# A change to a kernel

A Trainium2 kernel in raw Bass. Each change is traced through the code before it is run; then its result is given, and at the end why.

## The inputs

From the reference program:

~~~python
D_MODEL = 1024
BATCH = 1
SEQ = 256
DEPTH = 2
DEC_BATCH = 8
DEC_SEQ = 8
PAST_LEN = 256
PAGE_SIZE = 128
N_MIXERS = 2
N_ATTN_LAYERS = (DEPTH + 1) // 2
N_RET_LAYERS = DEPTH // 2
ATTN_HEADS = 16
ATTN_HEAD_DIM = 64
ATTN_WIDTH = ATTN_HEADS * ATTN_HEAD_DIM
IDX_HEADS = 8
IDX_DIM = 64
IDX_TOPK_MAX = 256
Q_BLOCK = 128
ROPE_THETA = 10000.0
ATTN_IN = 3 * ATTN_WIDTH + IDX_HEADS * IDX_DIM + IDX_DIM + IDX_HEADS
RET_HEADS = 4
RET_QK_DIM = D_MODEL // RET_HEADS
RET_V_DIM = 2 * D_MODEL // RET_HEADS
RET_CHUNK = 128
RET_IN = 2 * RET_HEADS * RET_QK_DIM + 2 * RET_HEADS * RET_V_DIM
N_EXPERTS = 16
N_GROUPS = 4
EXPERTS_PER_GROUP = N_EXPERTS // N_GROUPS
TOPK_EXPERTS = 2
EXPERT_DIM = D_MODEL // 2
DEEPNORM_ALPHA = (2 * DEPTH) ** 0.25
DEEPNORM_BETA = (8 * DEPTH) ** -0.25
LN_EPS = 1e-5
kernel_name = "hybrid_dsa_retention_moe_step"
F32 = jnp.float32
_drawn_inputs = setup_inputs
def setup_inputs(seed: int = 0) -> dict:
    key = jax.random.key(seed)
    ks = jax.random.split(key, 24)
    n_pages = PAST_LEN // PAGE_SIZE
    used = DEC_BATCH * n_pages
    pool = used + used // 4
    def nrm(k, shape, scale):
        return jax.random.normal(k, shape, F32) * scale
    return {
        'x_prompt': nrm(ks[0], (BATCH, SEQ, D_MODEL), 1.0),
        'x_sample': nrm(ks[1], (DEC_BATCH, DEC_SEQ, D_MODEL), 1.0),
        'cache_k': nrm(ks[2], (N_ATTN_LAYERS, pool, PAGE_SIZE, ATTN_HEADS, ATTN_HEAD_DIM), 1.0),
        'cache_v': nrm(ks[3], (N_ATTN_LAYERS, pool, PAGE_SIZE, ATTN_HEADS, ATTN_HEAD_DIM), 1.0),
        'cache_idx_k': nrm(ks[4], (N_ATTN_LAYERS, pool, PAGE_SIZE, IDX_DIM), 1.0),
        'state_ret': nrm(ks[5], (N_RET_LAYERS, DEC_BATCH, RET_HEADS, RET_QK_DIM, RET_V_DIM), 0.3),
        'page_table': jax.random.permutation(ks[6], pool)[:used].reshape(DEC_BATCH, n_pages).astype(jnp.int32),
        'w_in_attn': nrm(ks[7], (N_ATTN_LAYERS, D_MODEL, ATTN_IN), D_MODEL ** -0.5),
        'w_out_attn': nrm(ks[8], (N_ATTN_LAYERS, ATTN_WIDTH, D_MODEL), ATTN_WIDTH ** -0.5 * DEEPNORM_BETA),
        'w_in_ret': nrm(ks[9], (N_RET_LAYERS, D_MODEL, RET_IN), D_MODEL ** -0.5),
        'ret_norm_gain': 1.0 + nrm(ks[10], (N_RET_LAYERS, RET_HEADS * RET_V_DIM), 0.02),
        'w_out_ret': nrm(ks[11], (N_RET_LAYERS, RET_HEADS * RET_V_DIM, D_MODEL), (RET_HEADS * RET_V_DIM) ** -0.5 * DEEPNORM_BETA),
        'w_router': nrm(ks[12], (D_MODEL, N_EXPERTS), D_MODEL ** -0.5),
        'b_router': nrm(ks[13], (N_EXPERTS,), 0.01),
        'w_exp_gate': nrm(ks[14], (DEPTH, N_EXPERTS, D_MODEL, EXPERT_DIM), D_MODEL ** -0.5),
        'w_exp_up': nrm(ks[15], (DEPTH, N_EXPERTS, D_MODEL, EXPERT_DIM), D_MODEL ** -0.5),
        'w_exp_down': nrm(ks[16], (DEPTH, N_EXPERTS, EXPERT_DIM, D_MODEL), EXPERT_DIM ** -0.5 * DEEPNORM_BETA),
        'ln_gain': 1.0 + nrm(ks[17], (DEPTH, 2, D_MODEL), 0.02),
        'ln_bias': nrm(ks[18], (DEPTH, 2, D_MODEL), 0.02),
    }
def setup_inputs(seed=0):
    import zlib
    import numpy as np
    out = dict(_drawn_inputs(seed))
    spreads = {}
    factors = {'ret_norm_gain': 5.353}
    for name, (base, spread) in spreads.items():
        noise = np.random.default_rng([zlib.crc32(name.encode()), seed]).standard_normal(out[name].shape)
        drawn = base * np.exp(spread * noise) if base else spread * noise
        out[name] = __import__('jax').numpy.asarray(drawn.astype(out[name].dtype))
    for name, factor in factors.items():
        out[name] = (out[name] * factor).astype(out[name].dtype)
    return out
~~~

## The kernel

This version passes the check below. Parts that the changes do not touch are left out, as marked.

~~~python
from contextlib import ExitStack
import numpy as np
import concourse.bass as bass
from concourse import mybir
ALU = mybir.AluOpType
ACT = mybir.ActivationFunctionType
AX = mybir.AxisListType.X
F32 = mybir.dt.float32
F32R = mybir.dt.float32r
I32 = mybir.dt.int32
D = 1024
KC = D // 128
PROMPT, NSEQ, DSEQ = 256, 8, 8
SAMPLE = NSEQ * DSEQ
TOK = PROMPT + SAMPLE
ROWS = [128, 128, 64]
PAST, PAGE = 256, 128
HEADS, HD = 16, 64
# ... lines 19 to 21 left out
RH, RQ, RV = 4, 256, 512
NE, NGRP, EPG, ED = 16, 4, 4, 512
# ... lines 24 to 26 left out
BIG = 2.0 ** 120
TAKEN = -(2.0 ** 125)
W_KW = ID + IH
NRING, SLOT = 6, 4096
# ... lines 31 to 38 stand in the diff
    def load(key, s):
        place[key], before[key], held[s] = s, held.get(s), key
    def rounded(key, s):
        high[key], high_before[key], held[s] = s, held.get(s), key
    for n, u in enumerate(IN_ORDER):
# ... lines 44 to 51 left out
    for s, where in enumerate((1, 2, 0, 5, 4, 3, 1, 2)):
        load(("cache", s), where)
    load(("out", 0), 0)
    load(("out", 1), 5)
    for j in range(6):
        load(("moe0", j), j)
        held[j] = ("moe0", 3 * NE - 6 * (1 + (j < 2)) + j)
# ... lines 59 to 71 stand in the diff
        load(("moe1", j), j)
    return place, before, high, high_before
PLACE, BEFORE, HIGH, HIGH_BEFORE = plan_slots()
PARTED = [("in", u) for u in IN_ORDER] + [("rin", n) for n in range(12)] + [("rout", n) for n in range(4)]
WIDE = 256 + 2 * SAMPLE
LOW_X = KC * WIDE
# ... lines 78 to 87 left out
def last_product(unit):
    kind, u = unit
    if kind in ("moe0", "moe1"):
        p, what = u // 6, u % 6 // 2
# ... lines 92 to 97 stand in the diff
        use[key] = (bank, count[bank])
        count[bank] += 1
    def turn(name):
        for t in range(3):
# ... lines 102 to 174 left out
    moe(0)
    turn("x2")
    for n in range(8):
        for t in range(3):
# ... lines 179 to 203 stand in the diff
    turn("x3")
    moe(1)
    return use
USE = psum_uses()
# ... lines 208 to 214 stand in the diff
    pos = np.concatenate([np.arange(PROMPT), PAST + np.arange(SAMPLE) % DSEQ, np.zeros(64, int)])
    pos = pos.reshape(3, 128)
    def rope(d):
        inv = f(10000.0) ** (-np.arange(0, d, 2, dtype=f) / f(d))
        ang = pos.astype(f)[:, :, None] * inv[None, None, :]
        t = np.stack([np.cos(ang), np.sin(ang)], 2)
# ... lines 221 to 223 left out
    c = {"ident": np.eye(128), "tri": (i[:, None] < i[None, :]), "iota": np.tile(np.arange(TOK), (128, 1)),
         "first16": np.tile(NE - np.arange(NE), (128, 1)), "first4": np.tile(NGRP - np.arange(NGRP), (128, 1)),
# ... lines 226 to 248 left out
    inseq = (t64[None, :] // DSEQ == t64[:, None] // DSEQ)[:, None, :]
    sd[:64] = np.where((d8 >= 0) & inseq, np.exp(d8 * lg[None, :, None]) * ks, 0)
    c["sdecay"] = sd.reshape(128, -1)
    qd = np.exp((np.arange(DSEQ) + 1)[None, None, :] * lg[:, None, None]).repeat(2, 1)
    c["qdecay"] = np.tile(qd.reshape(1, -1), (128, 1))
# ... lines 254 to 260 stand in the diff
def nth(key, p):
    if isinstance(p, int):
        return USE[key(p)]
    (b, n1), (_, n2) = USE[key(1)], USE[key(2)]
    assert all(USE[key(i)] == (b, n1 + (i - 1) * (n2 - n1)) for i in range(1, NE // 2 - 1))
# ... lines 266 to 269 left out
    (b, n1), (_, n2) = USE[key(1)], USE[key(2)]
    assert all(USE[key(i)] == (b, n1 + (i - 1) * (n2 - n1)) for i in range(1, NE // 4))
    return b, g * (n2 - n1) + (2 * n1 - n2)
def columns(view, names):
    out, at = {}, 0
# ... lines 275 to 280 left out
        self.eng, self.sem, self.n = eng, sem, 0
# ... lines 282 to 285 left out
def build(nc, A, O):
    with ExitStack() as ctx:
        def sb(name, width, dt=F32, rows=128):
            return ctx.enter_context(nc.sbuf_tensor(name, [rows, width], dt))
        def sem(name):
            return ctx.enter_context(nc.semaphore(name))
        as_parts = {}
        def sb_with_parts(name, width):
            at = -(-nc.sbuf_base // 32) * 32
# ... lines 295 to 306 left out
        epst = sb("epst", 1)
# ... lines 308 to 311 left out
        ARENA = 22030
        narrow = nc.alloc_sbuf_tensor_at("narrow_parts", [128, KC * W_KW], F32R, offset=-(-nc.sbuf_base // 32) * 32)
        arena = sb_with_parts("arena", ARENA)
        bank = [ctx.enter_context(nc.psum_tensor(f"bank{b}", [128, 512], F32)) for b in range(8)]
# ... lines 316 to 325 left out
        at = [0]
# ... lines 327 to 351 left out
        at[0] = here + 3072
# ... lines 353 to 389 left out
        RC = columns(part(sum(RET_C.values()), 0), RET_C)
        at[0] = max(at[0], 2 * D)
        v = part(3 * RH * RV).rearrange("p (t h n) -> p t h n", t=3, h=RH)
        kt_flat = part(3 * D)
        kt = kt_flat.rearrange("p (t h d) -> p t h d", t=3, h=RH)
# ... lines 395 to 399 left out
        rst = part(3 * 20).rearrange("p (t j) -> p t j", t=3)
        innS = part(RH * 64).rearrange("p (h i) -> p h i", h=RH)
        at_kd = at[0]
        kd = part(D).rearrange("p (h d) -> p h d", h=RH)
        st_out = part(1024).rearrange("p (b n) -> p b n", b=2)
        here = at[0]
# ... lines 406 to 411 stand in the diff
        QM = part(RH * 2 * NSEQ * 32, here).rearrange("p (x s t) -> p x s t", x=RH * 2, s=NSEQ)
        bank_full = [sem(f"bank_full{b}") for b in range(8)]
        bank_free = [sem(f"bank_free{b}") for b in range(8)]
        landed = [sem(f"landed{i}") for i in range(NRING)]
        state_stored = [sem(f"state_stored{s}") for s in range(NSEQ)]
        dve_step, act_step = sem("dve_step"), sem("act_step")
        x_in, com_in, attn_c_in, ret_c_in = sem("x_in"), sem("com_in"), sem("attn_c_in"), sem("ret_c_in")
        router_in, gain_in, pages_in = sem("router_in"), sem("gain_in"), sem("pages_in")
        ln_in = [sem(f"ln_in{j}") for j in range(4)]
        ik_in = sem("ik_in")
        bro_in = sem("bro_in")
        zeroed = sem("zeroed")
        e_used, re_used = sem("e_used"), sem("re_used")
        r_ready, rk_ready = sem("r_ready"), sem("rk_ready")
        tile_stored = [sem(f"tile_stored{t}") for t in range(3)]
        v_stored, y_stored = sem("v_stored"), sem("y_stored")
        relu_used, qib_ready, bias_ready = sem("relu_used"), sem("qib_ready"), sem("bias_ready")
        qb_ready, new_kt = sem("qb_ready"), sem("new_kt")
        max_s, exp_s, p_s, o2_s = sem("max_s"), sem("exp_s"), sem("p_s"), sem("o2_s")
        max_ready, exp_ready, p_ready = sem("max_ready"), sem("exp_ready"), sem("p_ready")
        var_ready, std_ready, x_ready, y_begun = sem("var_ready"), sem("std_ready"), sem("x_ready"), sem("y_begun")
        logit_max, logit_exp, chosen_ready, most_ready = (sem("logit_max"), sem("logit_exp"), sem("chosen_ready"),
                                                          sem("most_ready"))
        oh_ready, g_ready = sem("oh_ready"), sem("g_ready")
        x_rounded, x_rest = sem("x_rounded"), sem("x_rest")
        over = [{e: sem(f"over_{e}{L}") for e in ("gate", "up", "down", "pe", "act", "dve")} for L in range(2)]
# ... lines 438 to 443 stand in the diff
        extra_landed = [sem("extra_landed0"), sem("extra_landed1")]
        ys_high, oht_ready = sem("ys_high"), sem("oht_ready")
        half_ready, silu_ready = sem("half_ready"), sem("silu_ready")
        NIN = len(IN_ORDER)
        block = ctx.enter_context(nc.Block())
        NPAIR = NE // 2
        def wait_full(eng, *key):
            b, n = USE[key]
            eng.wait_ge(bank_full[b], n + 1)
            return bank[b]
        def wait_emptied(eng, *key):
            b, n = USE[key]
            eng.wait_ge(bank_free[b], n + 1)
        def freed(key):
            return bank_free[USE[key][0]]
# ... lines 459 to 477 left out
        def weights(key):
            at = LOW_X if key == ("in", 7) else 0
            return slot(PLACE[key])[:, at:at + KC * width_of(key)].rearrange("p (k n) -> p k n", k=KC)
        def rounded(key):
            if key == ("in", 7):
                return narrow[:, :].rearrange("p (k n) -> p k n", k=KC)
            return single(slot(HIGH[key]).rearrange("p (k n) -> p k n", k=KC))
        def wait_landed(eng, key):
            eng.wait_ge(landed[PLACE[key]], LANDED[key])
        def wait_let_go(eng, key):
            if key and key[0] == "state":
                eng.wait_ge(state_stored[key[1]], 16)
            elif key and key[0] == "rout" and key[1] % 2 == 0:
# ... lines 491 to 496 stand in the diff
                return cols, roT[:, 4 * n:4 * n + 4, cols]
            return slice(320, 384), rlow[n][:, :, 256:320]
        def high_part(act, d):
            key = PARTED[d]
            wait_landed(act, key)
            wait_let_go(act, HIGH_BEFORE[key])
            for k in ([slice(0, 4), slice(4, 8)] if d == 0 else [slice(0, 8)]):
                act.activation(rounded(key)[:, k], weights(key)[:, k], ACT.Copy).then_inc(high_ready, 1)
        def low_part(dve, d):
            key = PARTED[d]
            dve.wait_ge(high_ready, d + 2)
            dve.tensor_tensor(single(weights(key)), weights(key), rounded(key), ALU.subtract).then_inc(low_ready, 1)
# ... lines 509 to 519 left out
        def expert_load(sp, L, j, p, parity=0):
# ... lines 521 to 551 left out
        def overflow_loads(sp, L):
# ... lines 553 to 558 left out
            wait_full(sp, "gate", L, NPAIR - 1)
# ... lines 560 to 562 left out
        def _(sp):
            sp.dma_start(pages[0:1, :], A["page_table"].rearrange("s g -> (s g)").rearrange("(o s) -> o s", o=1)).then_inc(pages_in, 16)
            for t in range(3):
                sp.dma_start(X[0:ROWS[t], t, :], token_rows(A["x_p"], A["x_s"], t)).then_inc(x_in, 16)
            for kind, u in STREAM:
# ... lines 568 to 574 stand in the diff
                        if L == 0:
                            overflow_loads(sp, L)
                    continue
                wait_let_go(sp, BEFORE[kind, u])
                where = PLACE[kind, u]
# ... lines 580 to 591 left out
        def _(pool):
# ... lines 593 to 612 left out
            for n in (4, 5):
                for t in range(3):
                    pool.wait_ge(r_ready, 3 * n + t + 1)
                    pool.dma_start(token_rows(O["k_p"], O["k_s"], t)[:, (n - 4) * 512:(n - 3) * 512],
                                   R[0:ROWS[t], t, :]).then_inc(tile_stored[t], 16)
            for t in range(3):
                wait_emptied(pool, "in", 7, t)
                pool.dma_start(token_rows(O["v_p"], O["v_s"], t), V[0:ROWS[t], t, :]).then_inc(v_stored, 16)
# ... lines 621 to 623 left out
            pool.wait_ge(v_stored, 3 * 16)
            pool.wait_ge(x_ready, 3)
            ln_load(1)
# ... lines 627 to 641 stand in the diff
            for t in range(3):
                pool.wait_ge(x_ready, 9 + t + 1)
                pool.dma_start(token_rows(O["y_p"], O["y_s"], t), X[0:ROWS[t], t, :]).then_inc(y_stored, 16)
            for t in range(3):
                pool.wait_ge(tile_stored[t], 3 * 16)
            for b in range(2):
                pool.wait_ge(sto_stored[b], RH * 16)
# ... lines 649 to 651 left out
        def wait_expert_landed(eng, L, j, p, parity, half):
# ... lines 653 to 661 left out
        def experts_pe(pe, L, fill, full):
# ... lines 663 to 693 left out
            def scatter(q, key_p, tiles=range(6)):
                for j in tiles:
# ... lines 696 to 699 left out
                    to, half = single(OHT[:, t * 128:t * 128 + r]), slice(h * 512, (h + 1) * 512)
# ... lines 701 to 811 left out
        def _(pe):
            def fill(key):
                b, n = USE[key]
                if n:
                    pe.wait_ge(bank_free[b], n)
                return bank[b]
            def full(key):
                return bank_full[USE[key][0]]
# ... lines 820 to 848 left out
            def project(ps, t, x, w, width=512, start=True, stop=True, halfway=None, of=(0, 1)):
                r = ROWS[t]
                for k in range(KC):
                    if k == KC // 2 and halfway:
                        halfway()
                    if len(w) == 1:
                        pairs = [(0, 0)]
                    else:
                        pairs = [(0, 0), (0, 1), (1, 0)] if t < 2 else [(1, 0), (1, 1)]
                        pairs = [(a, c) for a, c in pairs if c in of]
                    for i, (a, c) in enumerate(pairs):
                        at = dict(start=(start and k == i == 0), stop=(stop and k == KC - 1 and i == len(pairs) - 1))
                        if t < 2 or len(w) == 2:
                            last = pe.matmul(ps[:, 0:width], x(t, a, k), w[c][:, k, 0:width], **at)
                        else:
                            for j in range(2):
                                last = pe.matmul(ps[64 * j:64 * j + 64, 0:256], x(t, a, k), w[c][:, k, 256 * j:256 * j + 256], **at)
                return last
            def parts(key):
                return [rounded(key), single(weights(key))]
            def x_parts(t, part, k):
# ... lines 870 to 957 left out
            for n in range(16):
# ... lines 959 to 968 left out
                for j in range(2):
                    head = 2 * (2 * cc + j) + par
# ... lines 971 to 979 left out
            for s in range(NSEQ + 1):
# ... lines 981 to 998 left out
                if s < NSEQ:
# ... lines 1000 to 1005 left out
                    for i in range(2):
                        for g in range(4):
                            c, own = 2 * g + i, slice(32 * g, 32 * g + 32)
# ... lines 1009 to 1059 left out
            for t in range(3):
                for n in range(4):
                    wait_emptied(pe, "rturn", n, t)
                for n in range(4, 8):
                    wait_emptied(pe, "rin", n, t)
            ps = fill(("sinner",))
            for h in range(RH):
                for c in range(2):
# ... lines 1068 to 1078 stand in the diff
                wait_landed(pe, ("state", s))
                st = weights(("state", s))
                for c in range(2):
                    for h in range(RH):
                        last = pe.matmul(so[g][32 * h:32 * h + 32, :], QM[:, 2 * h + c, s, :], st[:, 2 * h + c, :],
# ... lines 1084 to 1096 stand in the diff
                for c in range(2):
                    last = pe.matmul(ps[:, 256:384], rkT[:, 2 * h + c, 128:256], rqT[:, 2 * h + c, 128:256], start=(c == 0), stop=(c == 1))
                last.then_inc(full(("inner", h)), 1)
                if h == 0:
                    pe.wait_ge(kd_ready, 1)
                for c in range(2):
                    ps = fill(("rstate", h, c))
                    for t in range(2):
                        last = pe.matmul(ps[:, :], kt[:, t, h, c * 128:(c + 1) * 128], v[:, t, h, :], start=(t == 0), stop=(t == 1))
                    last.then_inc(full(("rstate", h, c)), 1)
                wait_emptied(pe, "inner", h)
                ps = fill(("ro", h, 0))
                pe.matmul(ps[:, :], inn[:, 0:128], v[:, 0, h, :], start=True, stop=True).then_inc(full(("ro", h, 0)), 1)
# ... lines 1110 to 1128 stand in the diff
                    if u == 0 and kh == 1:
                        for t in range(3):
                            turn_o(3, t)
                    pe.wait_ge(low_ready, NIN + 12 + 2 * u + kh)
# ... lines 1133 to 1204 left out
        def _(act):
            step = Chain(act, act_step)
            def copy(out, in_):
                return act.activation(out, in_, ACT.Copy)
# ... lines 1209 to 1219 left out
            def staged(key, t, out, func=ACT.Copy, width=512):
                ps = wait_full(act, *key)
                if t < 2:
                    act.activation(out[:, 0:width], ps[:, 0:width], func).then_inc(freed(key), 1)
                    return
                copy(out[0:64, 0:width], ps[0:64, 0:width]).then_inc(half_ready, 1)
                if func != ACT.Copy:
                    wait_emptied(act, *key)
                    act.activation(out[0:64, 0:width], out[0:64, 0:width], func).then_inc(silu_ready, 1)
# ... lines 1229 to 1287 left out
            for n in range(16 + 2):
# ... lines 1289 to 1293 left out
                if n < 16:
# ... lines 1295 to 1297 left out
                    for j in range(2):
                        last = act.activation(P[:, n % 3, j * nk:(j + 1) * nk], P[:, n % 3, j * nk:(j + 1) * nk], ACT.Exp,
                                              bias=small[:, c + 2 + j:c + 3 + j], scale=HD ** -0.5, accum_out=small[:, c + 4 + j:c + 5 + j])
# ... lines 1301 to 1307 left out
            for s in range(NSEQ + 1):
# ... lines 1309 to 1315 left out
                if s:
# ... lines 1317 to 1319 left out
                    copy(PT[0:64, b % 2, 256:384], ps[0:64, 256:384]).then_inc(freed(("pturn_s", b)), 1)
                if s < NSEQ:
# ... lines 1322 to 1324 left out
                    act.activation(P[:, s % 2, 0:KEYS], ps[:, 0:KEYS], ACT.Exp, bias=small[:, c + 1:c + 2], scale=HD ** -0.5,
                                   accum_out=small[:, c + 2:c + 3]).then_inc(freed(("sattn", s)), 1)
            norm_act(act, 0)
            turned("x1")
            experts_act(act, 0)
# ... lines 1330 to 1338 stand in the diff
                        if k >= 2:
                            act.wait_ge(re_used, k - 1)
                        staged(("rin", n, t), t, RE[:, k % 2, :])
                    else:
                        staged(("rin", n, t), t, v[:, t, n - 4, :])
                    if 0 < n <= 4:
                        i, r = n - 1, ROWS[t]
# ... lines 1346 to 1391 stand in the diff
            turned("x3")
            experts_act(act, 1)
            norm_act(act, 3)
        def bass_step(a, start, count, stride, width):
            part, _ = a.ap[0], a.ap[1]
            return bass.AP(a.tensor, a.offset + start, [list(part), [stride, count], [1, width]])
        def experts_dve(dve, L, step):
# ... lines 1399 to 1500 left out
            def pair(p, parity, group, first=False, final=False):
# ... lines 1502 to 1524 left out
                for h in range(2):
                    ps, free = nth_full(lambda x, h=h: ("down", L, x, h), p)
                    dve.wait_ge(ys_high, p * 2 + (2 * NPAIR * L + h + 1))
                    half = slice(h * 512, (h + 1) * 512)
# ... lines 1529 to 1571 left out
        def _(dve):
# ... lines 1573 to 1590 left out
            def fold(count, key, out, width=512):
                dve.wait_ge(half_ready, count)
                ps, out = bank[USE[key][0]], out[0:64, 0:width]
                dve.tensor_tensor(out, out, ps[64:128, 0:width], ALU.add).then_inc(freed(key), 1)
# ... lines 1595 to 1652 left out
            for qt in range(2):
                nk = 128 * (qt + 1)
                for cc in range(2):
                    for par in range(2):
                        wait_emptied(dve, "index", qt, cc, par)
                        for j in range(2):
                            head = 2 * (2 * cc + j) + par
# ... lines 1660 to 1707 left out
            def scale(n):
# ... lines 1709 to 1775 left out
            def norm(L, k):
                j = 2 * L + k
                def summed(t, u):
                    r = ROWS[t]
                    ps = wait_full(dve, "proj", L, t, u)
                    parts = [(u * 512, 512, 0)] if t < 2 or L else [(u * 512, 256, 0), (u * 512 + 256, 256, 64)]
# ... lines 1782 to 1849 left out
            dve.tensor_tensor(kp, kp, RC["kdecay"].unsqueeze(2).to_broadcast([128, 2 * RH, RQ]), ALU.mult).then_inc(kd_ready, 1)
# ... lines 1851 to 1854 left out
            dve.wait_ge(rk_ready, 12)
            step(dve.memset(QM, 0.0))
            decay = RC["qdecay"].rearrange("p (x q) -> p x q", x=2 * RH)
            for s in range(NSEQ):
                last = dve.tensor_tensor(QM[:, :, s, 8 * (s % 4):8 * (s % 4) + 8], rqT[:, :, PROMPT + 8 * s:PROMPT + 8 * s + 8],
# ... lines 1860 to 1894 stand in the diff
                   .then_inc(freed(("inner", h)), 1)
                for t in range(2):
                    ps = wait_full(dve, "ro", h, t)
                    step(dve.bn_stats(rst[:, t, 0:6], ps[:, :]))
                    last = dve.bn_aggr(rst[:, t, 12:14], rst[:, t, 0:6])
# ... lines 1900 to 1913 stand in the diff
                cols = gated_places(n, t)[0]
                if n == 2 and t == 0:
                    for c in range(2):
# ... lines 1917 to 1946 stand in the diff
            norm(1, 1)
INS = {"x_p": lambda a: a["x_prompt"].reshape(PROMPT, D), "x_s": lambda a: a["x_sample"].reshape(SAMPLE, D),
       **{n: (lambda a, n=n: a[n]) for n in ("cache_k", "cache_v", "cache_idx_k", "state_ret", "page_table", "w_in_attn",
# ... lines 1950 to 1969 left out
~~~

## The check

Each version is built for the chip and then run in the instruction-level simulator with its race detector on. The run must end, and the outputs must be finite and agree with the reference within bounds. A version can fail by a data race, a semaphore race, a deadlock, NaN or inf, wrong values, a read of memory that it has not written, or a refusal by the build. The simulator fills memory that was never written with NaN and refuses most reads of bytes that still belong to an earlier tile. The race detector takes semaphore waits and drains, with what follows from them, as order. Queue order serves between TensorE's matmuls and transposes, except in the row-tile case below; on another engine it does not order a compute instruction's write after an earlier compute instruction's read, whatever the distance. It also counts as data races, when nothing orders them, two engines on one PSUM bank and 32-partition quadrant, reads included; two matmuls from different row tiles of one tiling mode into one bank and quadrant; and two Pool instructions in which different Q7 cores both read or both write the same 16 partitions, the cores being counted from each operand's start partition. A wait on an engine's compute instruction covers its earlier compute instructions. Most reads of SBUF or PSUM bytes last written under another tensor's name are refused, padding included.

## Change 1, to the kernel above

~~~diff
--- before.py
+++ after.py
@@ -31,8 +31,9 @@
 IN_ORDER = (6, 7, 0, 1, 2, 3, 4, 5)
 STREAM = ([("in", u) for u in IN_ORDER] + [("cache", s) for s in range(NSEQ)]
           + [("out", u) for u in range(2)] + [("moe0", n) for n in range(3 * NE)]
-          + [("rin", u) for u in range(8)] + [("state", s) for s in range(NSEQ)]
-          + [("rin", u) for u in range(8, 12)] + [("rout", u) for u in range(4)]
+          + [("rin", u) for u in range(8)] + [("state", 0), ("rin", 8), ("state", 1), ("state", 2), ("state", 3)]
+          + [("rin", 9), ("state", 4), ("state", 5), ("state", 6), ("rin", 10), ("state", 7), ("rin", 11)]
+          + [("rout", u) for u in range(4)]
           + [("moe1", n) for n in range(3 * NE)])
 def plan_slots():
     place, before, high, high_before, held = {}, {}, {}, {}, {}
@@ -59,13 +60,17 @@
     for n in range(8):
         load(("rin", n), n % 3)
         rounded(("rin", n), 4 + n % 2)
-    for s, where in enumerate((2, 0, 1, 4, 5, 2, 0, 1)):
-        load(("state", s), where)
-    for n, where, copy_at in ((8, 4, 5), (9, 2, 0), (10, 1, 4), (11, 5, 2)):
-        load(("rin", n), where)
-        rounded(("rin", n), copy_at)
+    for s in range(3):
+        load(("state", s), (2, 1, 5)[s])
+    for n, s in ((8, 3), (9, 5), (10, 7)):
+        load(("rin", n), 0)
+        rounded(("rin", n), 4)
+        for i in range(s, min(s + 2, NSEQ)):
+            load(("state", i), (2, 1, 5)[i % 3])
+    load(("rin", 11), 5)
+    rounded(("rin", 11), 2)
     held[3] = ("rin", 11)
-    for n, where, copy_at in ((0, 0, 1), (1, 4, 5), (2, 2, 3), (3, 0, 1)):
+    for n, where, copy_at in ((0, 0, 4), (1, 1, 3), (2, 5, 2), (3, 0, 4)):
         load(("rout", n), where)
         rounded(("rout", n), copy_at)
     for j in range(6):
@@ -92,6 +97,7 @@
         return (("gate", "up", "down")[what], int(kind[3]), p) + ((1,) if what == 2 else ())
     return {"in": ("in", IN_ORDER.index(u) if kind == "in" else 0, 2), "cache": ("pv_s", u), "out": ("proj", 0, 2, u),
             "rin": ("rin", u, 2), "rout": ("proj", 1, 2, u // 2)}[kind]
+TURNS_O = [(0, 0), (0, 1), (1, 0), (1, 1), (0, 2), (1, 2)] + [(n, t) for n in (2, 3) for t in range(3)]
 def psum_uses():
     count, use = [0] * 8, {}
     def take(key, bank):
@@ -179,25 +185,35 @@
             take(("rin", n, t), (3 * n + t) % 4)
             if 0 < n <= 4:
                 take(("rturn", n - 1, t), 4 + (3 * n + t) % 2)
+    def state(s):
+        for j in range(8):
+            take(("update", s, j), ((5, 0, 1, 2) if s % 3 == 2 else (3, 4, 5, 2))[j % 4])
+    def head(h):
+        take(("inner", h), 0)
+        take(("rstate", h, 0), 1)
+        take(("rstate", h, 1), 2)
+        take(("ro", h, 0), 3)
+        take(("ro", h, 1), 4)
     take(("sinner",), 1)
     take(("so", 0), 6)
     take(("so", 1), 7)
-    for s in range(NSEQ):
-        for j in range(8):
-            take(("update", s, j), 2 + j % 4)
-    for h in range(RH):
-        take(("inner", h), 0)
-        take(("rstate", h, 0), 4)
-        take(("rstate", h, 1), 5)
-        take(("ro", h, 0), 2 if h % 2 == 0 else 6)
-        take(("ro", h, 1), 3 if h % 2 == 0 else 7)
+    head(0)
     for n in range(4):
-        for t in range(3):
-            take(("rin", 8 + n, t), (3 * n + t) % 4)
-            if n:
-                take(("oturn", n - 1, t), 4 + (3 * n + t) % 2)
-    for t in range(3):
-        take(("oturn", 3, t), (5, 7, 5)[t])
+        take(("rin", 8 + n, 0), 0)
+        if n < 3:
+            state(3 * n)
+        take(("rin", 8 + n, 1), 1)
+        if n == 2:
+            state(7)
+        take(("rin", 8 + n, 2), 2)
+        if n < 2:
+            state(3 * n + 1)
+        if n < 3:
+            head(n + 1)
+        if n < 2:
+            state(3 * n + 2)
+    for i, (n, t) in enumerate(TURNS_O):
+        take(("oturn", n, t), 5 + i % 3)
     for u in range(2):
         for t in range(3):
             take(("proj", 1, t, u), 2 * t + u)
@@ -208,7 +224,7 @@
 COMMON = {"ident": 128, "tri": 128, "iota": TOK, "first16": NE, "first4": NGRP, "valid": 3}
 ATTN_C = {"rope": 3 * 2 * 32, "causal": 512, "scausal": KEYS, "rep": 128, "ofseq": NSEQ,
           "wsel": NSEQ * 64, "hrep": 64, "hsel": 4}
-RET_C = {"rrope": 3 * 2 * 128, "decay": RH * 256, "sdecay": RH * 64, "qdecay": 2 * RH * DSEQ,
+RET_C = {"rrope": 3 * 2 * 128, "sdecay": RH * 64, "decay": RH * 256, "qdecay": 2 * RH * DSEQ,
          "kdecay": 2 * RH, "ksel": NSEQ * RH}
 def constants():
     f = np.float32
@@ -254,7 +270,7 @@
     kd = 255 - i[:, None, None] - 128 * np.arange(2)[None, :, None]
     c["kdecay"] = (np.exp(kd * lg[None, None, :]) * ks).reshape(128, -1)
     k8 = np.exp((DSEQ - 1 - i % DSEQ)[:, None, None] * lg[None, None, :]) * ks
-    c["ksel"] = np.where((i[:, None] // DSEQ == np.arange(NSEQ)[None, :])[:, :, None], k8, 0).reshape(128, -1)
+    c["ksel"] = np.where((i[:, None] % SAMPLE // DSEQ == np.arange(NSEQ)[None, :])[:, :, None], k8, 0).reshape(128, -1)
     pack = lambda names: np.concatenate([np.asarray(c[n], f).reshape(128, names[n]) for n in names], 1)
     return pack(COMMON), pack(ATTN_C), pack(RET_C)
 GAMMA8 = [float(np.exp(DSEQ * np.log(1.0 - 2.0 ** (-5.0 - h)))) for h in range(RH)]
@@ -406,6 +422,7 @@
         RE = part(1024).rearrange("p (b n) -> p b n", b=2)
         rropeA = part(512)
         RR = part(1024).rearrange("p (b n) -> p b n", b=2)
+        SG = [arena[:, 512:1024], arena[:, at[0] - 512:at[0]]]
         rlow = [kt_flat[:, n * 4 * WIDE:(n + 1) * 4 * WIDE] for n in range(2)]
         rlow += [arena[:, at_kd:at_kd + 4 * WIDE], arena[:, here + 1024:here + 1024 + 4 * WIDE]]
         rlow = [a.rearrange("p (c t) -> p c t", c=4) for a in rlow]
@@ -438,6 +455,7 @@
         sto_stored = [sem("sto_stored0"), sem("sto_stored1")]
         rvar, rstd, rnmr, o_ready = sem("rvar"), sem("rstd"), sem("rnmr"), sem("o_ready")
         qm_ready, kd_ready, go_ready = sem("qm_ready"), sem("kd_ready"), sem("go_ready")
+        twice_ready, sample_go = sem("twice_ready"), sem("sample_go")
         high_ready, low_ready, first_low_ready, x_high = (sem("high_ready"), sem("low_ready"), sem("first_low_ready"),
                                                           sem("x_high"))
         ro_high, ro_ready, rout_used = sem("ro_high"), sem("ro_ready"), sem("rout_used")
@@ -491,6 +509,13 @@
                 eng.wait_ge(rout_used, key[1] // 2 + 1)
             elif key:
                 wait_full(eng, *last_product(key))
+        def sample_gate(n):
+            if n < 2:
+                return arena[64 * n:64 * n + 64, 0:512]
+            return v[64:128, 2, n, :]
+        def update_of(j):
+            h, c = 2 * (j // 4) + j % 2, j // 2 % 2
+            return h, c, slice(64 * (j % 2), 64 * (j % 2) + 64)
         def gated_places(n, t):
             if t < 2:
                 cols = slice(t * 128, t * 128 + 128)
@@ -568,7 +593,7 @@
                 if kind in ("moe0", "moe1"):
                     if u == 0:
                         L = int(kind[3])
-                        for j in ((4, 3, 1, 2, 0, 5), (4, 5, 2, 3, 0, 1))[L]:
+                        for j in ((4, 3, 1, 2, 0, 5), (1, 3, 2, 5, 0, 4))[L]:
                             wait_let_go(sp, BEFORE[kind, j])
                             sp.dma_start(expert_slot(j), expert_weights(L, j // 2, j % 2)).then_inc(landed[j], 16)
                         expert_loads(sp, L)
@@ -627,15 +652,25 @@
             pool.wait_ge(x_ready, 6)
             pool.dma_start(arena[:, 0:sum(RET_C.values())], A["c_ret"]).then_inc(ret_c_in, 16)
             pool.dma_start(gain, A["ret_norm_gain"][0].rearrange("(c p) -> p c", p=128), allow_slow_non_contiguous=True).then_inc(gain_in, 16)
-            for s in range(NSEQ):
+            def store_state(s):
                 wait_emptied(pool, "update", s, 7)
                 pool.dma_start(O["state_s"][s].rearrange("h (c p) n -> p (h c) n", p=128),
                                weights(("state", s))).then_inc(state_stored[s], 16)
-            for n in range(2 * RH):
-                wait_emptied(pool, "rstate", n // 2, n % 2)
-                pool.dma_start(O["state_p"][n // 2, (n % 2) * 128:(n % 2 + 1) * 128, :], st_out[:, n % 2, :]).then_inc(sto_stored[n % 2], 16)
-            wait_emptied(pool, "inner", RH - 1)
-            pool.wait_ge(kd_ready, NSEQ + 1)
+            def store_prompt_state(h):
+                for c in range(2):
+                    wait_emptied(pool, "rstate", h, c)
+                    pool.dma_start(O["state_p"][h, c * 128:(c + 1) * 128, :], st_out[:, c, :]).then_inc(sto_stored[c], 16)
+            store_prompt_state(0)
+            for n in range(2):
+                store_state(3 * n)
+                store_state(3 * n + 1)
+                store_prompt_state(n + 1)
+                store_state(3 * n + 2)
+            store_state(6)
+            store_state(7)
+            store_prompt_state(3)
+            pool.wait_ge(go_ready, 8)
+            pool.wait_ge(sample_go, 4)
             ln_load(2)
             pool.wait_ge(x_ready, 9)
             ln_load(3)
@@ -1068,11 +1103,12 @@
                     last = pe.matmul(ps[0:64, h * 64:(h + 1) * 64], rkT[:, 2 * h + c, PROMPT:TOK], rqT[:, 2 * h + c, PROMPT:TOK],
                                      start=(c == 0), stop=(c == 1))
             last.then_inc(full(("sinner",)), 1)
-            wait_emptied(pe, "sinner")
-            pe.wait_ge(qm_ready, 1)
             so = [fill(("so", g)) for g in range(2)]
-            for s in range(NSEQ):
+            def state(s):
                 g = s // 4
+                if s == 0:
+                    wait_emptied(pe, "sinner")
+                    pe.wait_ge(qm_ready, 1)
                 if s % 4 == 0:
                     for h in range(RH):
                         pe.matmul(so[g][32 * h:32 * h + 32, :], innS[0:64, h, 32 * g:32 * g + 32], v[0:64, 2, h, :], start=True, stop=False)
@@ -1084,13 +1120,15 @@
                                          start=False, stop=(s % 4 == 3 and c == 1))
                 if s % 4 == 3:
                     last.then_inc(full(("so", g)), 1)
+                if s == 0:
+                    pe.wait_ge(twice_ready, 5)
                 pe.wait_ge(kd_ready, s + 2)
                 for j in range(8):
-                    h, c = j // 2, j % 2
+                    h, c, own = update_of(j)
                     ps = fill(("update", s, j))
-                    pe.matmul(ps[:, :], kd[0:64, h, c * 128:(c + 1) * 128], v[0:64, 2, h, :],
+                    pe.matmul(ps[:, :], kd[own, h, c * 128:(c + 1) * 128], v[own, 2, h, :],
                               start=True, stop=True).then_inc(full(("update", s, j)), 1)
-            for h in range(RH):
+            def head(h):
                 ps = fill(("inner", h))
                 for c in range(2):
                     pe.matmul(ps[:, 0:256], rkT[:, 2 * h + c, 0:128], rqT[:, 2 * h + c, 0:256], start=(c == 0), stop=(c == 1))
@@ -1110,19 +1148,39 @@
                 ps = fill(("ro", h, 1))
                 pe.matmul(ps[:, :], inn[:, 128:256], v[:, 0, h, :], start=True, stop=False)
                 pe.matmul(ps[:, :], inn[:, 256:384], v[:, 1, h, :], start=False, stop=True).then_inc(full(("ro", h, 1)), 1)
+            def gate(n, t):
+                if t == 0:
+                    pe.wait_ge(low_ready, NIN + 8 + n)
+                project(fill(("rin", 8 + n, t)), t, x_parts, parts(("rin", 8 + n))).then_inc(full(("rin", 8 + n, t)), 1)
             def turn_o(n, t):
-                pe.wait_ge(go_ready, 3 * n + t + 1)
+                if t < 2:
+                    pe.wait_ge(go_ready, 2 * n + t + 1)
+                else:
+                    pe.wait_ge(sample_go, n + 1)
                 ps = fill(("oturn", n, t))
                 r = ROWS[t]
                 for c in range(4):
                     last = pe.transpose(ps[:, c * 128:c * 128 + r], v[0:r, t, n, c * 128:(c + 1) * 128], ident[0:r, 0:r])
                 last.then_inc(full(("oturn", n, t)), 1)
-            for n in range(4):
-                pe.wait_ge(low_ready, NIN + 8 + n)
-                for t in range(3):
-                    project(fill(("rin", 8 + n, t)), t, x_parts, parts(("rin", 8 + n))).then_inc(full(("rin", 8 + n, t)), 1)
-                    if n:
-                        turn_o(n - 1, t)
+            head(0)
+            for n in range(3):
+                gate(n, 0)
+                state(3 * n)
+                gate(n, 1)
+                if n == 2:
+                    state(7)
+                gate(n, 2)
+                if n < 2:
+                    state(3 * n + 1)
+                head(n + 1)
+                if n < 2:
+                    state(3 * n + 2)
+            for t in range(3):
+                gate(3, t)
+                for i in (2 * t, 2 * t + 1):
+                    turn_o(*TURNS_O[i])
+            for t in range(3):
+                turn_o(2, t)
             for u in range(2):
                 banks = [fill(("proj", 1, t, u)) for t in range(3)]
                 for kh in range(2):
@@ -1330,9 +1388,10 @@
             high_part(act, NIN)
             norm_act(act, 1)
             turned("x2")
+            def twice(x):
+                copy(x[64:128], x[0:64]).then_inc(twice_ready, 1)
             for n in range(8):
-                if n < 7:
-                    high_part(act, NIN + n + 1)
+                high_part(act, NIN + n + 1)
                 for t in range(3):
                     k = 3 * n + t
                     if n < 4:
@@ -1346,46 +1405,78 @@
                         ps = wait_full(act, "rturn", i, t)
                         dst = (rqT if i < 2 else rkT)[:, 4 * (i % 2):4 * (i % 2) + 4, t * 128:t * 128 + r]
                         copy(dst, ps[:, :].rearrange("p (c t) -> p c t", c=4)[:, :, 0:r]).then_inc(freed(("rturn", i, t)), 1)
-            high_part(act, NIN + 8)
-            for g in range(2):
-                act.wait_ge(rvar, g + 1)
-                act.activation(rst[:, 2, 14:15], rst[:, 2, 13:14], ACT.Sqrt, bias=epst[:, 0:1]).then_inc(rstd, 1)
-                act.wait_ge(rnmr, g + 1)
-                for h in range(RH):
-                    ps = bank[USE["so", g][0]]
-                    o = 32 * h
-                    last = act.activation(v[32 * g:32 * g + 32, 2, h, :], ps[o:o + 32, :], ACT.Identity,
-                                          bias=rst[o:o + 32, 2, 16:17], scale=rst[o:o + 32, 2, 15:16])
-                last.then_inc(freed(("so", g)), 1)
-            for h in range(RH):
+                if n == 4:
+                    act.wait_ge(rk_ready, 12)
+                    twice(kt[:, 2, :, :])
+                if n > 4:
+                    wait_emptied(act, "rin", n - 1, 2)
+                    twice(v[:, 2, n - 5, :])
+            wait_emptied(act, "rin", 7, 2)
+            twice(v[:, 2, 3, :])
+            def deviation(rows, count):
+                act.wait_ge(rvar, count)
+                act.activation(rst[:, rows, 14:15], rst[:, rows, 13:14], ACT.Sqrt, bias=epst[:, 0:1]).then_inc(rstd, 1)
+                act.wait_ge(rnmr, count)
+            def head(h):
                 for c in range(2):
                     ps = wait_full(act, "rstate", h, c)
                     if h:
                         act.wait_ge(sto_stored[c], 16 * h)
                     copy(st_out[:, c, :], ps[:, :]).then_inc(freed(("rstate", h, c)), 1)
-                act.wait_ge(rvar, 2 + h + 1)
-                act.activation(rst[:, 0:2, 14:15], rst[:, 0:2, 13:14], ACT.Sqrt, bias=epst[:, 0:1]).then_inc(rstd, 1)
-                act.wait_ge(rnmr, 2 + h + 1)
+                if h:
+                    high_part(act, NIN + 8 + h)
+                deviation(slice(0, 2), h + 1)
                 for t in range(2):
                     ps = wait_full(act, "ro", h, t)
                     act.activation(v[:, t, h, :], ps[:, :], ACT.Identity, bias=rst[:, t, 16:17], scale=rst[:, t, 15:16])\
                        .then_inc(freed(("ro", h, t)), 1)
+            def sample_outputs():
+                for g in range(2):
+                    deviation(slice(2, 3), RH + g + 1)
+                    for h in range(RH):
+                        ps = bank[USE["so", g][0]]
+                        o = 32 * h
+                        last = act.activation(v[32 * g:32 * g + 32, 2, h, :], ps[o:o + 32, :], ACT.Identity,
+                                              bias=rst[o:o + 32, 2, 16:17], scale=rst[o:o + 32, 2, 15:16])
+                    last.then_inc(freed(("so", g)), 1)
+            def gate(n, t):
+                key = ("rin", 8 + n, t)
+                ps = wait_full(act, *key)
+                if t < 2:
+                    k = 2 * n + t
+                    if k >= 2:
+                        act.wait_ge(go_ready, k - 1)
+                    act.activation(SG[t], ps[:, :], ACT.Silu).then_inc(freed(key), 1)
+                    return
+                if n == 2:
+                    wait_full(act, "update", NSEQ - 1, 7)
+                copy(sample_gate(n), ps[0:64, :]).then_inc(half_ready, 1)
+                wait_emptied(act, *key)
+                act.activation(sample_gate(n), sample_gate(n), ACT.Silu).then_inc(silu_ready, 1)
             def round_gated(n, t):
                 wait_emptied(act, "oturn", n, t)
                 cols, high = gated_places(n, t)
                 copy(single(high), rlow[n][:, :, cols]).then_inc(ro_high, 1)
-            for n in range(4):
-                high_part(act, NIN + 9 + n)
+            wait_emptied(act, "sinner")
+            head(0)
+            for n in range(3):
                 for t in range(3):
-                    k = 3 * n + t
-                    if k >= 2:
-                        act.wait_ge(go_ready, k - 1)
-                    staged(("rin", 8 + n, t), t, RE[:, k % 2, :], func=ACT.Silu)
-                    if n:
-                        round_gated(n - 1, t)
+                    gate(n, t)
+                head(n + 1)
+            sample_outputs()
+            gate(3, 0)
+            high_part(act, NIN + 12)
+            for i in (0, 1):
+                round_gated(*TURNS_O[i])
+            gate(3, 1)
+            for i in (2, 3):
+                round_gated(*TURNS_O[i])
+            gate(3, 2)
+            for i in (4, 5):
+                round_gated(*TURNS_O[i])
             high_part(act, NIN + 13)
-            for t in range(3):
-                round_gated(3, t)
+            for i in range(6, 12):
+                round_gated(*TURNS_O[i])
             for n in (14, 15):
                 high_part(act, NIN + n)
             norm_act(act, 2)
@@ -1860,35 +1951,34 @@
                                          decay, ALU.mult)
             last.then_inc(qm_ready, 1)
             for n in (5, 6, 7):
-                if n == 6:
-                    low_part(dve, NIN + 7)
+                if n > 5:
+                    low_part(dve, NIN + n + 1)
                 fold(NIN + n + 1, ("rin", n, 2), v[:, 2, n - 4, :])
             ps = wait_full(dve, "sinner")
             dve.tensor_tensor(innS[0:64].rearrange("p h i -> p (h i)"), ps[0:64, 0:256], RC["sdecay"][0:64, :], ALU.mult)\
                .then_inc(freed(("sinner",)), 1)
             ksel = RC["ksel"].rearrange("p (s h) -> p s h", s=NSEQ)
-            for s in range(NSEQ):
-                if s:
+            def keys_of(s):
+                if s == 0:
+                    dve.wait_ge(twice_ready, 1)
+                else:
                     wait_full(dve, "update", s - 1, 7)
-                dve.tensor_tensor(kd[0:64], kt[0:64, 2], ksel[0:64, s, :].unsqueeze(2).to_broadcast([64, RH, RQ]), ALU.mult)\
-                   .then_inc(kd_ready, 1)
+                dve.tensor_tensor(kd, kt[:, 2], ksel[:, s, :].unsqueeze(2).to_broadcast([128, RH, RQ]), ALU.mult).then_inc(kd_ready, 1)
+            def state(s):
                 st = weights(("state", s))
                 for j in range(8):
+                    h, c, _ = update_of(j)
                     ps = wait_full(dve, "update", s, j)
-                    dve.scalar_tensor_tensor(out=st[:, j, :], in0=st[:, j, :], scalar=GAMMA8[j // 2], in1=ps[:, :],
+                    dve.scalar_tensor_tensor(out=st[:, 2 * h + c, :], in0=st[:, 2 * h + c, :], scalar=GAMMA8[h], in1=ps[:, :],
                                              op0=ALU.mult, op1=ALU.add).then_inc(freed(("update", s, j)), 1)
-            for g in range(2):
-                ps = wait_full(dve, "so", g)
-                if g:
-                    wait_emptied(dve, "so", 0)
-                step(dve.bn_stats(rst[:, 2, 0:6], ps[:, :]))
-                dve.bn_aggr(rst[:, 2, 12:14], rst[:, 2, 0:6]).then_inc(rvar, 1)
-                dve.wait_ge(rstd, g + 1)
-                step(dve.reciprocal(rst[:, 2, 15:16], rst[:, 2, 14:15]))
-                dve.scalar_tensor_tensor(out=rst[:, 2, 16:17], in0=rst[:, 2, 12:13], scalar=-1.0, in1=rst[:, 2, 15:16],
+                if s < NSEQ - 1:
+                    keys_of(s + 1)
+            def scales(rows, count):
+                dve.wait_ge(rstd, count)
+                step(dve.reciprocal(rst[:, rows, 15:16], rst[:, rows, 14:15]))
+                dve.scalar_tensor_tensor(out=rst[:, rows, 16:17], in0=rst[:, rows, 12:13], scalar=-1.0, in1=rst[:, rows, 15:16],
                                          op0=ALU.mult, op1=ALU.mult).then_inc(rnmr, 1)
-            wait_emptied(dve, "so", 1)
-            for h in range(RH):
+            def head(h):
                 ps = wait_full(dve, "inner", h)
                 dve.tensor_tensor(inn[:, 0:256], ps[:, 0:256], RC["decay"][:, h * 256:(h + 1) * 256], ALU.mult)
                 dve.tensor_tensor(inn[:, 256:384], ps[:, 256:384], RC["decay"][:, h * 256:h * 256 + 128], ALU.mult)\
@@ -1900,14 +1990,27 @@
                     if t == 0:
                         step(last)
                 last.then_inc(rvar, 1)
-                dve.wait_ge(rstd, 2 + h + 1)
-                step(dve.reciprocal(rst[:, 0:2, 15:16], rst[:, 0:2, 14:15]))
-                dve.scalar_tensor_tensor(out=rst[:, 0:2, 16:17], in0=rst[:, 0:2, 12:13], scalar=-1.0, in1=rst[:, 0:2, 15:16],
-                                         op0=ALU.mult, op1=ALU.mult).then_inc(rnmr, 1)
-                for t in range(2):
-                    wait_emptied(dve, "ro", h, t)
-                if h == 1:
-                    low_part(dve, NIN + 8)
+                scales(slice(0, 2), h + 1)
+            def sample_outputs():
+                for g in range(2):
+                    ps = wait_full(dve, "so", g)
+                    if g:
+                        wait_emptied(dve, "so", 0)
+                    step(dve.bn_stats(rst[:, 2, 0:6], ps[:, :]))
+                    dve.bn_aggr(rst[:, 2, 12:14], rst[:, 2, 0:6]).then_inc(rvar, 1)
+                    scales(slice(2, 3), RH + g + 1)
+                wait_emptied(dve, "so", 1)
+            def gate(n, t):
+                wait_emptied(dve, "rin", 8 + n, t)
+                wait_emptied(dve, "ro", n, t)
+                dve.tensor_tensor(v[:, t, n, :], v[:, t, n, :], SG[t], ALU.mult).then_inc(go_ready, 1)
+            def half(n):
+                dve.wait_ge(half_ready, NIN + 8 + n + 1)
+                key = ("rin", 8 + n, 2)
+                dve.tensor_tensor(sample_gate(n), sample_gate(n), bank[USE[key][0]][64:128, :], ALU.add).then_inc(freed(key), 1)
+            def sample_gated(n):
+                dve.wait_ge(silu_ready, n + 1)
+                dve.tensor_tensor(v[0:64, 2, n, :], v[0:64, 2, n, :], sample_gate(n), ALU.mult).then_inc(sample_go, 1)
             def gained(n, t):
                 ps = wait_full(dve, "oturn", n, t)
                 r = ROWS[t]
@@ -1917,30 +2020,54 @@
                         dve.wait_ge(sto_stored[c], 16 * RH)
                 dve.tensor_tensor(rlow[n][:, :, cols], ps[:, :].rearrange("p (c t) -> p c t", c=4)[:, :, 0:r],
                                   gain[:, 4 * n:4 * n + 4].unsqueeze(2).to_broadcast([128, 4, r]), ALU.mult).then_inc(freed(("oturn", n, t)), 1)
-            def gated_low(n, t):
-                dve.wait_ge(ro_high, 3 * n + t + 1)
+            def gated_low(i):
+                n, t = TURNS_O[i]
+                dve.wait_ge(ro_high, i + 1)
                 cols, high = gated_places(n, t)
                 dve.tensor_tensor(single(rlow[n][:, :, cols]), rlow[n][:, :, cols], single(high),
                                   ALU.subtract).then_inc(ro_ready, 1)
+            keys_of(0)
+            head(0)
+            for n in range(3):
+                gate(n, 0)
+                state(3 * n)
+                gate(n, 1)
+                if n == 2:
+                    state(7)
+                half(n)
+                if n < 2:
+                    state(3 * n + 1)
+                head(n + 1)
+                low_part(dve, NIN + 9 + n)
+                if n < 2:
+                    state(3 * n + 2)
+            sample_outputs()
+            for n in range(3):
+                sample_gated(n)
             dve.wait_ge(gain_in, 16)
-            for n in range(4):
-                low_part(dve, NIN + 9 + n)
-                for t in range(3):
-                    k, r = 3 * n + t, ROWS[t]
-                    if t == 2:
-                        fold(NIN + 8 + n + 1, ("rin", 8 + n, t), RE[:, k % 2, :])
-                        dve.wait_ge(silu_ready, n + 1)
-                    wait_emptied(dve, "rin", 8 + n, t)
-                    dve.tensor_tensor(v[0:r, t, n, :], v[0:r, t, n, :], RE[0:r, k % 2, :], ALU.mult).then_inc(go_ready, 1)
-                    if n:
-                        gained(n - 1, t)
-                        if k > 3:
-                            gated_low((k - 4) // 3, (k - 4) % 3)
-            for t in range(3):
-                gained(3, t)
-                gated_low((8 + t) // 3, (8 + t) % 3)
-            gated_low(3, 2)
-            for n in (13, 14, 15):
+            gate(3, 0)
+            low_part(dve, NIN + 12)
+            for i in (0, 1):
+                gained(*TURNS_O[i])
+            gate(3, 1)
+            for i in (0, 1):
+                gated_low(i)
+            for i in (2, 3):
+                gained(*TURNS_O[i])
+            half(3)
+            sample_gated(3)
+            for i in range(4, 6):
+                gated_low(i - 2)
+                gained(*TURNS_O[i])
+            for i in (4, 5):
+                gated_low(i)
+            low_part(dve, NIN + 13)
+            for i in range(6, 12):
+                gained(*TURNS_O[i])
+                if i > 6:
+                    gated_low(i - 1)
+            gated_low(11)
+            for n in (14, 15):
                 low_part(dve, NIN + n)
             norm(1, 0)
             experts_dve(dve, 1, step)
~~~

### Trace

1. The diff, hunk by hunk.
- `STREAM` and `plan_slots`: state loads are interleaved with `rin` 8 to 11; states use slots 2, 1, 5; `rin` 8 to 10 load to 0 with the high part in 4; `rin` 11 uses 5 and 2; `rout` pairs become (0,4), (1,3), (5,2), (0,4).
- `TURNS_O`, `psum_uses`: new order; `update` on banks (3,4,5,2) or (5,0,1,2), `ro` on 3 and 4, gates on 0 to 2, `oturn` on 5 to 7.
- `RET_C`, `ksel`: `sdecay` moves before `decay`; `ksel` rows 64 to 127 repeat rows 0 to 63.
- `SG`, `twice_ready`, `sample_go`, `sample_gate`, `update_of`: new.
- SP: wait order of the `moe1` slots.
- Pool: stores reordered; `ln_load(2)` waits on `go_ready` 8 and `sample_go` 4.
- PE, ACT, DVE: `state`, `head` and `gate` are interleaved; ACT gains `twice`; DVE gains `keys_of`, `half`, `sample_gated`.

2. Where do the new buffers lie? `RC` starts at 0: `rrope` 0:768, `sdecay` 768:1024, `decay` 1024:2048. `SG[0]` is 512:1024 and covers `sdecay`, which DVE reads for `sinner`. ACT runs `wait_emptied(act, "sinner")` before its first gate, and that wait also covers DVE's earlier instructions. `sample_gate(0)` and `(1)` are columns 0:512, partitions 0:64 and 64:128. The readers of `rrope` are left out. `SG[1]` is `here`+2048:2560, just past `QM` (`here`+0:2048), so the live `QM` is untouched.

3. `rlow[3]` spans `here`+1024:2560 and overlaps `SG[1]`. Does `gained(3, 0)` overwrite bytes that DVE's `gate(3, 1)` still reads? `gated_low(2)` waits for `ro_high` 3, which ACT gives after `wait_emptied(act, "oturn", 1, 0)`. That increment comes from a `gained` placed after `gate(3, 1)`, and a wait covers the earlier instructions. Ordered.

4. Row tiles in `update`. `update_of` gives j=0: h 0, rows 0:64; j=1: h 1, rows 64:128; j=7: h 3, c 1, rows 64:128. For s=0, even j go to banks 3 and 5, odd j to 4 and 2; for s=2, even to 5 and 1, odd to 0 and 2. Each reuse of a bank passes `fill`, which waits for `bank_free`, so two row tiles never write one bank unordered. The eight j cover each (h, c) once.

5. Who writes the upper halves? `twice(kt[:, 2, :, :])` is increment 1, after `rk_ready` 12; DVE's `keys_of(0)` waits for 1. The four `v` heads give 2 to 5, each after the `fold` frees ("rin", n, 2); PE waits `twice_ready` 5 at s=0. `keys_of(s)` reads `kt` and `ksel` both from partition 0. `kd_ready` stands at s+2 after `keys_of(s)`, matching PE, and the rewrite of `kd` waits for ("update", s-1, 7).

6. The slots. SP loads state 0 (after `rin` 5), `rin` 8 (after `rin` 6), states 1 and 2 (after `rin` 7), state 3 (state 0 stored), `rin` 9 (after ("rin", 8, 2)). ACT's `head(1)` rounds `rin` 9: pool stores prompt state 0, then state 0, and neither needs `head(1)`. `rin` 10 follows state 6, which needs state 3 stored; pool reaches it after prompt state 1 and state 2. `rin` 11 needs state 5 stored, its high part state 6; pool stores 5 and 6 before prompt state 3. No cycle appears.

7. Bank order. PE issues `head(0)`, `gate(0,0)`, `state(0)`, `gate(0,1)`, `gate(0,2)`, `state(1)`, `head(1)`, `state(2)`, and for n=2 `gate`, `state(6)`, `gate`, `state(7)`, `gate`, `head(3)`; `psum_uses` takes in that order. At n=3 it takes the gates before the `oturn` uses, but on banks 0 to 2 against 5 to 7, so each count holds. `state(1)` needs bank 2 from `half(0)`, which DVE runs before its `state(1)`. `oturn` on banks 6 and 7 needs `sample_outputs`, which ACT runs before `gate(3, 0)`.

8. Removed waits. The old head loop ended with `wait_emptied(dve, "ro", h, t)`, guarding `rst` against the next head. DVE's `gate(n, t)` now has that wait for both t before `head(n + 1)`. `rvar`, `rstd` and `rnmr` count 1 to 4 for heads and 5, 6 for the sample groups on both engines. `SG[t]` reuse waits `go_ready` k-1 = 2(n-1)+t+1, the read of `gate(n-1, t)`. ACT's overwrite of `v[0:64, 2, h]` follows `wait_full(act, "update", 7, 7)` in `gate(2, 2)`, which also guards `v[64:128, 2, 3]`. `ln_load(2)` follows the last reads of `SG` and `sample_gate`; its target is left out.

9. Legality of the new operands. `half(n)` adds `sample_gate(n)` and `bank[...][64:128, :]`: one SBUF input, one PSUM input. DVE's `gate` multiplies `v[:, t, n, :]` by `SG[t]`, both from partition 0. That leaves `sample_gated`:
`dve.tensor_tensor(v[0:64, 2, n, :], v[0:64, 2, n, :], sample_gate(n), ALU.mult)`.
- n=0: second input `arena[0:64, 0:512]`, start 0, equal to the first.
- n=1: `arena[64:128, 0:512]`, start 64 against 0.
- n=2 and n=3: `v[64:128, 2, n, :]`, start 64 against 0.

Both inputs are SBUF. The Trainium skill, "VectorE: DVE Perf Modes", states that the compiler back end compares the start partitions of the SBUF inputs of `tensor_tensor` and refuses the instruction with NCC_IBIR297 when they differ; the exemptions it names concern other instructions with a pointer scalar in PSUM. The replaced line multiplied `v[0:r, ...]` by `RE[0:r, ...]`, both from 0, and `fold` takes partitions 64:128 from PSUM. The mismatch is new, in three instructions.

10. Weighing. Steps 2 to 8 found every traced access ordered, the counts matching and no cycle; the riskiest of them, `SG[0]` over `sdecay`, is closed by `wait_emptied(act, "sinner")`. Step 9 found three instructions with SBUF inputs starting at partitions 0 and 64. That fault depends on no schedule and is met when the kernel is built for the chip, before any simulation. The forecast is a refusal by the build at `sample_gated(1)`.

Verdict before the run: the build refuses it (chance of passing: 22 in 100).

### Result

The version failed with a data race.

~~~text
RaceCondition: Serialization hazard (Vector (DVE) instruction with SBUF inputs in different quadrants then Vector (DVE) read through the second SBUF read interface): the earlier instruction is DVE instruction #835 and engine DVE is only synchronized with DVE instructions through #832 when the current instruction issues; the earlier instruction's two SBUF tensor inputs start in different quadrants (groups of 32 partitions), the current one has two SBUF tensor inputs or may run in a two-port perf mode (trn2: and reads a quadrant of the earlier one's second input), and the engine does not wait until it is empty before any instruction after the earlier one, the current one included: it can hang.
Earlier instruction:
I-8702 : DVE TensorTensor wait:S[silu_ready]>=3 out=[dt.float32@arena_set+7272:[[22030, 64], [1, 512]]] in=[dt.float32@arena_set+7272:[[22030, 64], [1, 512]], dt.float32@arena_set+1417192:[[22030, 64], [1, 512]]] op=AluOpType.mult  update:S[sample_go]++1
Current instruction:
I-8706 : DVE TensorTensor wait:S[bank_free3]>=52 out=[dt.float32@arena_set+3688:[[22030, 128], [1, 512]]] in=[dt.float32@arena_set+3688:[[22030, 128], [1, 512]], dt.float32@arena_set+512:[[22030, 128], [1, 512]]] op=AluOpType.mult  update:S[go_ready]++1
~~~

## Trying a fix

Step 9 found the operands, though the detector stopped them, not the build. The earlier instruction, `silu_ready` 3, is `sample_gated(2)`; 1417192 = 64 × 22030 + 7272 puts its second input at partition 64. The current one is `gate(3, 0)`. Heads 1 and 3 share the slip.

~~~diff
--- before.py
+++ after.py
@@ -513,5 +513,7 @@
             if n < 2:
                 return arena[64 * n:64 * n + 64, 0:512]
-            return v[64:128, 2, n, :]
+            return RE[0:64, n - 2, :]
+        def sample_rows(n):
+            return slice(64, 128) if n == 1 else slice(0, 64)
         def update_of(j):
             h, c = 2 * (j // 4) + j % 2, j // 2 % 2
@@ -1437,5 +1439,6 @@
                         ps = bank[USE["so", g][0]]
                         o = 32 * h
-                        last = act.activation(v[32 * g:32 * g + 32, 2, h, :], ps[o:o + 32, :], ACT.Identity,
+                        top = sample_rows(h).start + 32 * g
+                        last = act.activation(v[top:top + 32, 2, h, :], ps[o:o + 32, :], ACT.Identity,
                                               bias=rst[o:o + 32, 2, 16:17], scale=rst[o:o + 32, 2, 15:16])
                     last.then_inc(freed(("so", g)), 1)
@@ -2011,5 +2014,5 @@
             def sample_gated(n):
                 dve.wait_ge(silu_ready, n + 1)
-                dve.tensor_tensor(v[0:64, 2, n, :], v[0:64, 2, n, :], sample_gate(n), ALU.mult).then_inc(sample_go, 1)
+                dve.tensor_tensor(v[0:64, 2, n, :], v[sample_rows(n), 2, n, :], sample_gate(n), ALU.mult).then_inc(sample_go, 1)
             def gained(n, t):
                 ps = wait_full(dve, "oturn", n, t)
~~~

Every `sample_gated` pair now starts in one quadrant: heads 0, 2 and 3 at partition 0, head 1 at 64. `RE` shares bytes with `QM`, but ACT's existing wait for ("update", 7, 7) follows the last `QM` matmul and the last reads of `v[64:128, 2, 1]`. No count changes. The remaining risks are a left-out user of `RE` and a later fault that this stop hid; a pass is likelier than not. Chance of passing: 80 in 100.

The patched version passed the check.

The pass confirms that aligning the inputs removes the hazard; the patched version was not run on a chip. The patch cures the fault: no multiply in `sample_gated` has SBUF inputs that start in different quadrants, and no wait was added. It gives up the change's placing of gates 2 and 3 in `v[64:128, 2, n, :]`; they now lie in `RE`. Heads 1 to 3 were mended together, so no run tested one alone.

## Why change 1 failed

The message reports a serialization hazard on VectorE, not two unordered accesses to data. The rule comes from the Trainium skill, "VectorE: DVE Perf Modes", and the message repeats it. An instruction whose two SBUF inputs start in different quadrants can hang trn2 with a later one whose reads through the second SBUF read interface share a quadrant with its second input. A wait on the earlier instruction, a drain, or a held instruction after it, the later one included, prevents this.

`sample_gated(1)` is followed by `sample_gated(2)`, which is held because its second input starts at 64. `gate(3, 0)` starts every operand at 0, so it is not held. `SG[0]` covers partitions 64:128 too, and the waits on ScalarE before this multiply do not cover `sample_gated(2)`.

Before the change no such pair stood here: the multiply read `RE[0:r, k % 2, :]` from partition 0. By the skill page a chip can hang here (not run).

The trace in hindsight. Step 9 found the right line, but step 10 drew the wrong failure from it and declared it "met when the kernel is built for the chip". This assumed that NCC_IBIR297 would stop this build. It did not: the check builds a version before it simulates it, and the run reached the race detector. The check's build thus did not make the refusal that the skill page describes.

The section that step 9 cited also states the hang rule for this kind of instruction. No step looked at the VectorE instruction after each `sample_gated`. The printed order is `sample_gated(n)` for n up to 2, `dve.wait_ge(gain_in, 16)`, then `gate(3, 0)`, with no wait on `sample_go`. That shows the exposed pair and points at n=2 rather than n=1.

To carry over. When a VectorE instruction has two SBUF tensor inputs that start in different quadrants, follow the next VectorE instructions until a wait on it, a drain or a held instruction appears. Check whether any instruction before that point reads one of its second input's quadrants through the second read interface.
